# A change to a kernel

A Trainium2 kernel in Tile. Each change is traced through the code before it is run; then its result is given, and at the end why.

## The inputs

From the reference program:

~~~python
D_MODEL = 1024
BATCH = 1
SEQ = 1024
DEPTH = 1
DEC_BATCH = 1
DEC_SEQ = 512
PAST_LEN = 128
HEAD_DIM = 64
N_HEADS = D_MODEL // HEAD_DIM
NA_HEADS = N_HEADS // 2
DIL_HEADS = N_HEADS - NA_HEADS
NA_WIDTH = NA_HEADS * HEAD_DIM
DIL_WIDTH = DIL_HEADS * HEAD_DIM
QKV_WIDTH = 3 * (NA_WIDTH + DIL_WIDTH)
D_FF = -(-8 * D_MODEL // (3 * 256)) * 256
GRID_W = 64
NA_ROWS = 8
NA_COLS = 16
NA_KEY_COLS = 2 * NA_COLS
DIL_PATTERNS = ((128, 1), (512, 4), (2048, 16))
RMS_EPS = 1e-6
NEG = -1e30
kernel_name = "hymba_style_natten_dilated_encoder"
_first_inputs = setup_inputs
_narrow_inputs = setup_inputs
_drawn_inputs = setup_inputs
def setup_inputs(seed: int = 0) -> dict:
    key = jax.random.key(seed)
    ks = jax.random.split(key, 14)
    nrm = lambda k_, shp, sc: jax.random.normal(k_, shp, jnp.float32) * sc
    gain = lambda k_, n: 1.0 + 0.01 * jax.random.normal(k_, (DEPTH, n), jnp.float32)
    return {
        "x_prompt": jax.random.normal(ks[0], (BATCH, SEQ, D_MODEL), jnp.float32),
        "x_sample": jax.random.normal(ks[1], (DEC_BATCH, DEC_SEQ, D_MODEL), jnp.float32),
        "w_in": nrm(ks[2], (DEPTH, D_MODEL, QKV_WIDTH), D_MODEL ** -0.5),
        "rpb": nrm(ks[3], (DEPTH, NA_HEADS, 2 * NA_ROWS - 1, 2 * NA_COLS - 1), 0.02),
        "g_attn": gain(ks[4], D_MODEL),
        "g_na": gain(ks[5], NA_WIDTH),
        "g_dil": gain(ks[6], DIL_WIDTH),
        "w_out": nrm(ks[7], (DEPTH, D_MODEL, D_MODEL), D_MODEL ** -0.5),
        "g_ffn": gain(ks[8], D_MODEL),
        "w_gate": nrm(ks[9], (DEPTH, D_MODEL, D_FF), D_MODEL ** -0.5),
        "w_up": nrm(ks[10], (DEPTH, D_MODEL, D_FF), D_MODEL ** -0.5),
        "w_down": nrm(ks[11], (DEPTH, D_FF, D_MODEL), D_FF ** -0.5),
        "g_final": 1.0 + 0.01 * jax.random.normal(ks[12], (D_MODEL,), jnp.float32),
    }
def setup_inputs(seed=0):
    import zlib
    import numpy as np
    out = dict(_first_inputs(seed))
    spreads = {}
    factors = {'rpb': 5.59, 'g_attn': 4.668, 'g_na': 8.0, 'g_dil': 8.0, 'g_ffn': 8.0, 'g_final': 5.756}
    for name, (base, spread) in spreads.items():
        noise = np.random.default_rng([zlib.crc32(name.encode()), seed]).standard_normal(out[name].shape)
        drawn = base * np.exp(spread * noise) if base else spread * noise
        out[name] = __import__('jax').numpy.asarray(drawn.astype(out[name].dtype))
    for name, factor in factors.items():
        out[name] = (out[name] * factor).astype(out[name].dtype)
    return out
def setup_inputs(seed=0):
    out = dict(_narrow_inputs(seed))
    wider = {'g_na': 6.29, 'g_dil': 6.28, 'g_ffn': 4.8, 'g_final': 6.5}
    for name, times in wider.items():
        mean = out[name].mean()
        out[name] = (mean + times * (out[name] - mean)).astype(out[name].dtype)
    return out
def setup_inputs(seed=0):
    import zlib
    import numpy as np
    out = dict(_drawn_inputs(seed))
    spreads = {}
    factors = {}
    for name, (base, spread) in spreads.items():
        noise = np.random.default_rng([zlib.crc32(name.encode()), seed]).standard_normal(out[name].shape)
        drawn = base * np.exp(spread * noise) if base else spread * noise
        out[name] = __import__('jax').numpy.asarray(drawn.astype(out[name].dtype))
    for name, factor in factors.items():
        out[name] = (out[name] * factor).astype(out[name].dtype)
    return out
~~~

## The kernel

This version passes the check below. Parts that the changes do not touch are left out, as marked.

~~~python
import math
from contextlib import ExitStack
import concourse.bass as bass
import concourse.tile as tile
from concourse import mybir
from concourse._compat import with_exitstack
F32 = mybir.dt.float32
F32R = mybir.dt.float32r
F16 = mybir.dt.float16
I32 = mybir.dt.int32
AF = mybir.ActivationFunctionType
ALU = mybir.AluOpType
# ... lines 13 to 15 left out
P = 128
D = 1024
NK = D // P
DFF = 2816
NFF = DFF // P
HD = 64
TS, TP = 512, 1024
NT = (TS + TP) // P
RPB = 15 * 31
PAD = 144
NA = 23
BIG = 1e30
SHIFT = 14.0 * math.log(2.0)
EPS = 1e-6
BW = 1600
LAG = 3
DF = 0.8
SQ = 4
TL = 3
NO = 4
TB, P16, PTB = 3, 4, 3
BANKS = dict(mm=("mm", 3), sc=("sc", 3), pv=("pv", 2))
ON_POOL = (1, 3, 5, 7)
SQUARES = (0, 0, 0, 1, 1, 0, 1, 1)
SY = 11
ORDER = (2, 0, 1)
class Stream:
    def __init__(self, name, T, x, xT, row0):
        self.name, self.T, self.x, self.xT, self.row0 = name, T, x, xT, row0
        self.nq = T // P
        self.nch = T // 512
        self.rows = T // 64
        self.krows = 12 if T == TP else 8
# ... lines 49 to 55 left out
):
    nc = tc.nc
    S = Stream("s", TS, x_sample, xT_sample, 0)
    R = Stream("p", TP, x_prompt, xT_prompt, TS)
    cst = ctx.enter_context(tc.tile_pool(name="cst", bufs=1))
    small = ctx.enter_context(tc.tile_pool(name="small", bufs=6))
    wp = tc.alloc_tile_pool(name="wp", bufs=1)
    dram = ctx.enter_context(tc.tile_pool(name="dram", bufs=1, space=DRAM))
    kinds = dict(BANKS)
    psum = [tc.alloc_tile_pool(name="ps", bufs=2, space=PSUM)]
    def bank(kind, name, n=512):
        tag, bufs = kinds[kind]
# ... lines 68 to 73 left out
    gn = cst.tile([P, 2, NK], F32, name="gn")
# ... lines 75 to 78 left out
    for st in (S, R):
        for g in "ab":
            o_d[st.name, g] = dram.tile([st.T, 512], F32, name=f"o_{g}{st.name}")
    x2_d = dram.tile([TS + TP, D], F32, name="x2_d")
    def rsqrt_ops(ss, n, inv, out=None, kind="rq", bufs=3):
        x, z, y = (small.tile([P, n], F32, tag=kind + c, name=kind + c, bufs=bufs) for c in "xzy")
        v = nc.vector
        yield v.tensor_scalar(out=x, in0=ss, scalar1=inv, scalar2=EPS, op0=ALU.mult, op1=ALU.add)
# ... lines 87 to 104 left out
    def split(hi, lo, src, eng=None, scale=None):
        eng = eng or nc.vector
        if scale is None:
            return (nc.scalar.activation(hi, src, AF.Copy),
                    eng.tensor_tensor(out=lo, in0=src, in1=hi.bitcast(F32), op=ALU.subtract))
        return (nc.scalar.activation(hi, src, AF.Copy, scale=scale),
                eng.scalar_tensor_tensor(out=lo, in0=src, scalar=scale, in1=hi.bitcast(F32), op0=ALU.mult,
                                         op1=ALU.subtract))
    units, raws, ready = [], {}, {}
    def w_load(i, eng=None):
        if i < len(units) and i not in raws and i not in ready:
            raw = wp.tile([P, NK, P], F32, tag="wraw", name="wraw", bufs=2)
            (eng or nc.gpsimd).dma_start(out=raw, in_=units[i].rearrange("(k p) f -> p k f", p=P))
            raws[i] = raw
    def w_split(i):
# ... lines 120 to 129 stand in the diff
        for (ah, al, bh, bl) in ops:
            for a, b in ((ah, bh), (ah, bl), (al, bh)):
                latest[0] = nc.tensor.matmul(out=out, lhsT=a, rhs=b, start=first and i == 0, stop=i == last,
                                              skip_group_check=not first)
                i += 1
                if i % 6 == 0:
                    yield
    agenda = []
    def after(n, fn):
        agenda.append([n, fn])
    def tick():
        for e in list(agenda):
# ... lines 142 to 145 left out
    def flush():
        while agenda:
            agenda.pop(0)[1]()
    def run(gen):
        for _ in gen:
# ... lines 151 to 153 left out
    for st, g, c in pairs:
        for which in ORDER:
            col = (0 if g == "a" else 1536) + 512 * which + c * P
            units.append(w_in[:, col:col + P])
    n_in = len(units)
    hp = tc.alloc_tile_pool(name="hp", bufs=2)
    ra = tc.alloc_tile_pool(name="ra", bufs=2)
    rb = tc.alloc_tile_pool(name="rb", bufs=2, side="right")
    def sumsq(xt, junk):
        ss = small.tile([P, 1], F32, tag="ss", name="ss")
        nc.scalar.activation(junk, xt, AF.Square, accum_out=ss)
        return ss
    def transposed(src, dst, k0):
        pt = bank("mm", "pt")
        for k in range(4):
            nc.tensor.transpose(out=pt[:, k * P:(k + 1) * P], in_=src[:, (k0 + k) * P:(k0 + k + 1) * P],
                                identity=ident)
        dst(pt)
    def transposed_whole(src, put, tag="dn"):
        pts = [bank(tag, "pt2") for _ in range(2)]
        for k in range(NK):
            nc.tensor.transpose(out=pts[k // 4][:, k % 4 * P:(k % 4 + 1) * P], in_=src[:, k * P:(k + 1) * P],
# ... lines 176 to 185 stand in the diff
        ins = load.dma_start(out=z, in_=src)
        if behind is not None:
            tc.add_manual_dep(ins.ins, behind.ins.name, mybir.DependencyInfo(
                mybir.DependencyClass.Sync, mybir.DependencyReason.DATA), reason="room for the chunk")
        return z
    def prompt_sums(c, tags):
        ss = small.tile([P, 4], F32, tag="ssx", name="ssx", bufs=2)
        xs = []
        def load():
            for n, tag in enumerate(tags):
                xs.append(room(tag, "x_sq"))
                yield nc.sync.dma_start(out=xs[n], in_=R.x[(4 * c + n) * P:(4 * c + n + 1) * P, :])
        def add():
            for n, x in enumerate(xs):
                nc.scalar.activation(x, x, AF.Square, accum_out=ss[:, n:n + 1])
                yield
        return ss, load(), add()
    def sample_sums():
        ss = small.tile([P, 2, 4], F32, tag="sss", name="sss", bufs=1)
        for n in range(4):
            for h in range(2):
                z = half_tile(nc.gpsimd, S.x[n * P:(n + 1) * P, h * 512:(h + 1) * 512])
                nc.scalar.activation(z, z, AF.Square, accum_out=ss[:, h, n:n + 1])
                yield
        nc.vector.tensor_tensor(out=ss[:, 0], in0=ss[:, 0], in1=ss[:, 1], op=ALU.add)
        rsqrt(ss[:, 0], 4, 1.0 / D, out=rs_x[:, 0])
        yield
    def row_room(kind):
        return bank(kind, "row"), rb.tile([P, 512], F32, tag="p16", name="dgs", bufs=P16)
# ... lines 215 to 222 left out
    def h_room(st, c):
        hT[st.name, c] = (hp.tile([P, NK, 512], F32R, tag="hth", name="hth"),
                          hp.tile([P, NK, 512], F32R, tag="htl", name="htl"))
        return hT[st.name, c]
    def h_put(h, xs, row, pool=()):
# ... lines 228 to 231 left out
        for k in range(NK):
            nc.scalar.activation(h[0][:, k], xs[k], AF.Copy)
            if k + 1 < NK:
                scaled(k + 1)
            (nc.gpsimd if k in pool else nc.vector).tensor_tensor(out=h[1][:, k], in0=xs[k], in1=h[0][:, k].bitcast(F32), op=ALU.subtract)
            yield
    def x_load(c, tags):
        for n, tag in enumerate(tags):
            xt = room(tag, "xt")
            for j in range(2):
                x, k = xt[:, j * 512:(j + 1) * 512], 2 * n + j
                nc.sync.dma_start(out=x, in_=R.xT[k * P:(k + 1) * P, c * 512:(c + 1) * 512])
                yield x
    def sample_prep():
# ... lines 246 to 249 left out
        for k in range(NK):
            xs.append(half_tile(nc.gpsimd, S.xT[k * P:(k + 1) * P, :], behind))
# ... lines 252 to 259 left out
    def bias_load():
        for t in range(3):
            f = rb.tile([P, NA + 1, 32], F32, tag="p16", name="bias_e", bufs=P16)
# ... lines 263 to 268 left out
    def bias_rows(loaded):
        for t, f in enumerate(loaded):
            nc.vector.tensor_tensor(out=f[:, :NA], in0=f[:, NA:].to_broadcast([P, NA, 32]), in1=f[:, :NA],
                                    op=ALU.subtract)
# ... lines 273 to 276 left out
    tabs = [rb.tile([P, 768], F32, tag=f"taba{i}", name=f"taba{i}", bufs=1) for i in range(2)]
# ... lines 278 to 296 left out
    def qkv(pi):
        st, g, c = pairs[pi]
        T = st.T
        nx = T + (256 if g == "b" and st.nch == 2 else 0)
        res = {}
        base = 3 * pi
        own = [slice(0, 64), slice(64, 128)]
        def proj(which, ch):
            u = base + ORDER.index(which)
            w_split(u)
            wh, wl = ready[u]
            if u + 1 < n_in:
                w_load(u + 1)
            hh, hl = hT[st.name, ch]
# ... lines 311 to 317 stand in the diff
                    if u + 2 < n_in:
                        w_load(u + 2)
                if i == 3:
                    (q_put, k_put, v_put)[which](ch, acc)
                yield
        def dst(z, ch):
            if g == "a":
                return z[:, T - (ch + 1) * 512: T - ch * 512]
# ... lines 326 to 334 stand in the diff
            if ch == 0:
                res["vT"] = ra.tile([P, T], F32, tag="vT", name="vT", bufs=1)
            nc.scalar.activation(dst(res["vT"], ch), rev(acc), AF.Copy)
            if ch == st.nch - 1:
                after(2, v_scale)
        def v_scale():
            am = small.tile([P, 1], F32, tag="am", name="am", bufs=2)
            ex = small.tile([P, 1], F32, tag="ex", name="ex", bufs=2)
            res["sc"] = sc = small.tile([P, 1], F32, tag="sc", name="vsc")
            nc.vector.tensor_reduce(out=am, in_=res["vT"], axis=AX, op=ALU.max, apply_absolute_value=True)
# ... lines 345 to 347 left out
            nc.vector.tensor_scalar(out=sc.bitcast(I32), in0=ex.bitcast(I32), scalar1=-1.0,
                                    scalar2=float(267 << 23), op0=ALU.mult, op1=ALU.add)
            res["dg"] = dg = ra.tile([P, P], F32, tag="dg", name="dg", bufs=1)
            nc.vector.tensor_scalar(out=dg, in0=ident, scalar1=ex, scalar2=2.0 ** -27, op0=ALU.mult, op1=ALU.mult)
            after(1, v_high)
        def v_high():
            vT, sc = res["vT"], res["sc"]
            if g == "b":
                res["vn"] = rb.tile([P, 2, nx // P, P], F16, tag="vnb", name="vnb", bufs=1)
                res["v"] = [res["vn"][:, i] for i in range(2)]
                res["v16"] = [rb.tile([P, nx], F16, tag="p16", name=f"v16_{i}", bufs=P16) for i in range(2)]
                nc.scalar.activation(res["v16"][0][:, :T], vT, AF.Copy, scale=sc)
                after(2, v_low_b)
            else:
                m = 4 * st.rows * 32 // P
                res["vn"] = rb.tile([P, 2, m, P], F16, tag="vna", name="vna", bufs=1)
                res["v"] = [res["vn"][:, i] for i in range(2)]
                v_high_a(0)
        def v_low_b():
            vT, sc, (hi, lo) = res["vT"], res["sc"], res["v16"]
            nc.vector.scalar_tensor_tensor(out=lo[:, :T], in0=vT, scalar=sc, in1=hi[:, :T],
                                           op0=ALU.mult, op1=ALU.subtract)
            for i, z in enumerate((hi, lo)):
                if nx > T:
                    borders(z)
                nc.sync.dma_start_transpose(out=res["v"][i], in_=z)
            v_undo()
        def v_high_a(half):
            vT, sc = res["vT"], res["sc"]
            parts = [rb.tile([P, 2, st.rows * 32], F16, tag="p16", name=f"va{i}", bufs=P16) for i in range(2)]
            vv = vT.rearrange("p (r c) -> p r c", c=64)
            srcs = []
            for n in range(2):
                c0 = (32, 24, 8, 0)[2 * half + n]
                o0, o1 = (z[:, n, :].rearrange("p (r c) -> p r c", c=32) for z in parts)
                nc.scalar.activation(o0, vv[:, :, c0:c0 + 32], AF.Copy, scale=sc)
                srcs.append((o0, o1, vv[:, :, c0:c0 + 32]))
            def low():
                for o0, o1, src in srcs:
                    nc.vector.scalar_tensor_tensor(out=o1, in0=src, scalar=sc, in1=o0,
                                                   op0=ALU.mult, op1=ALU.subtract)
                m = 2 * st.rows * 32 // P
                for i in range(2):
                    nc.sync.dma_start_transpose(out=res["v"][i][:, half * m:(half + 1) * m],
                                                in_=parts[i].rearrange("p n t -> p (n t)"))
                if half == 0:
                    v_high_a(1)
                else:
                    v_undo()
            after(2, low)
        def v_undo():
            up = bank("pv", "up", P)
            nc.tensor.matmul(out=up, lhsT=ones, rhs=res["dg"], start=True, stop=True)
            undo = ra.tile([P, P], F32, tag="undo", name="undo")
            nc.scalar.activation(undo, up, AF.Copy)
            res["undo"] = undo
        def k_put(ch, acc):
            if ch == 0:
                if st is S:
                    z = rb.tile([P, 2, T], F32R, tag="ka", name="ka", bufs=3)
# ... lines 408 to 425 stand in the diff
                if st is S:
                    z = ra.tile([P, 2, T], F32R, tag="qa", name="qa", bufs=4)
                    res["q"] = [z[:, i] for i in range(2)]
                else:
                    res["q"] = [ra.tile([P, T], F32R, tag="qa", name=f"qa{i}", bufs=4) for i in range(2)]
            z = [q[:, ch * 512:(ch + 1) * 512] for q in res["q"]]
            src = acc
            if g == "b":
                z = [q.rearrange("p (c j) -> p c j", c=4) for q in z]
                src = acc.rearrange("p (j c) -> p c j", c=4)
            for i in range(2):
                nc.scalar.activation(z[i][own[i]], src[own[i]], AF.Copy, scale=-0.125)
            def low():
                for i in range(2):
                    nc.vector.scalar_tensor_tensor(out=z[i][own[1 - i]], in0=src[own[i]], scalar=-0.125,
                                                   in1=z[i][own[i]].bitcast(F32), op0=ALU.mult, op1=ALU.subtract)
            after(2, low)
        done[pi] = res
        if pi == 0:
            rest = opening(proj)
            for _ in rest:
                yield
            return
        if pi == len(order) - 1:
            def late():
                for _ in range(SY):
                    yield
                yield from sample_prep()
            extra, by_chunk = late(), True
        elif pi == SQ:
            extra, by_chunk = sample_sums(), False
        elif pi == len(pairs) - 1:
# ... lines 458 to 460 left out
        turns = [(which, ch) for which in ORDER for ch in range(st.nch)]
        if by_chunk:
            turns.sort(key=lambda z: z[1])
        for which, ch in turns:
            for _ in proj(which, ch):
                next(extra, None)
                yield
        for _ in extra:
            yield
    def opening(proj):
# ... lines 471 to 487 left out
                tick()
            next(g, None)
        def turns(put, others):
            for k in range(NK):
                next(put)
                others(k)
                if k % 2:
# ... lines 495 to 501 stand in the diff
            nc.sync.dma_start(out=ident, in_=ident_d)
            slices = x_load(0, ("qa", "qa", "qa", "qa"))
            xs = [next(slices), next(slices)]
            w_load(0, nc.sync)
            w_load(1, nc.sync)
            first = row_room("sc")
            next(adds)
            next(adds)
            spread(first, rsqrt(ss[:, :2], 2, 1.0 / D))
# ... lines 511 to 514 left out
            row = spread(first, rsqrt(ss[:, 2:], 2, 1.0 / D), 2)
            ss, load, adds = prompt_sums(1, squares)
            for _ in range(3):
                next(load)
                xs += [next(slices), next(slices)]
            next(load)
            root = rsqrt_ops(ss, 4, 1.0 / D, out=rs_x[:, 1])
            def others(k):
                for _ in range(SQUARES[k]):
                    next(adds)
# ... lines 525 to 531 stand in the diff
            row = spread(row_room("sc"), rs_x[:, 1])
            b = turns(h_put(h1, ys, row, ON_POOL), lambda k: None)
            alone(proj(1, 0), [[], [], [lambda: next(b)], []])
            follow(b, [proj(2, 1), proj(0, 1)], [[], [], [], []])
            alone(proj(1, 1), [[]] * 4)
        yield
    done = {}
    class Block:
        pass
    heads = {}
    def blocks_of(pi):
        st, g, c = pairs[pi]
        out = []
        for i in range(2):
            seq = range(st.nq) if g == "b" or st.nch == 1 else (0, 4, 1, 5, 2, 6, 3, 7)
            for j, b in enumerate(seq):
                k = Block()
                k.pi, k.i, k.b, k.j = pi, i, b, j
                out.append(k)
        return out
    def tables(k):
        st, g, c = pairs[k.pi]
        h = 2 * c + k.i
        key = ("b", k.pi, h) if g == "b" else ("a", k.pi, h, 0 if st.nch == 1 else (0, 1, 1, 2)[k.b % 4])
        if key in heads:
            return heads[key]
        if g == "b":
            wd = BW if st.nch == 2 else 896
            tab = rb.tile([P, wd], F32, tag="tabb", name="tabb", bufs=2)
            nc.gpsimd.dma_start(out=tab, in_=tabb_d[h, :, :wd])
        else:
            tab = load_bias(st, h, key[3])
        heads[key] = tab
        return tab
    def scores(k):
        st, g, c = pairs[k.pi]
# ... lines 568 to 593 stand in the diff
                                two(tab[:, o:o + P], P + (3 - n) * 32), slice(512, 768)))
                k.vt += [(1 - rr) * 4 + n, 8 + rr]
        else:
            c0 = (32, 24, 8, 0)[n]
            r0 = (4 - 4 * rr) if st.nch == 2 else 0
# ... lines 599 to 605 stand in the diff
    def two(ap, stride):
        return bass.AP(tensor=ap.tensor, offset=ap.offset, ap=[ap.ap[0], [stride, 2], [1, P]])
    def softmax(k):
        n = k.n
        k.t = t = ra.tile([P, n], F32, tag="t", name="t", bufs=TB)
        mt = 3e38
        for src, tab, z in k.parts:
            o = t[:, z] if len(src.shape) == 2 else t[:, z].rearrange("p (a b) -> p a b", a=2)
            m1 = small.tile([P, 1], F32, tag="mt", name="mt")
            nc.vector.tensor_tensor_reduce(out=o, in0=src, in1=tab, scale=1.0, scalar=mt,
                                           op0=ALU.add, op1=ALU.min, accum_out=m1)
            mt = m1
        if k.j % 4 == 0:
            heads["den"] = small.tile([P, 4, 1], F32, tag="den", name="den", bufs=4)
        k.den4 = heads["den"]
        k.den = k.den4[:, k.j % 4]
        nc.scalar.activation(t, t, AF.Exp, bias=mt, scale=-1.0, accum_out=k.den)
        k.p16 = rb.tile([P, 2, n], F16, tag="p16", name="p16", bufs=P16)
        nc.scalar.activation(k.p16[:, 0], t, AF.Copy, scale=16384.0)
    def low_part(k):
        n = k.n
        nc.vector.scalar_tensor_tensor(out=k.p16[:, 1], in0=k.t, scalar=16384.0, in1=k.p16[:, 0],
                                       op0=ALU.mult, op1=ALU.subtract)
        k.pT = rb.tile([P, 2 * n // P, P], F16, tag="pT", name="pT", bufs=PTB)
        nc.sync.dma_start_transpose(out=k.pT, in_=k.p16.rearrange("p a t -> p (a t)"))
    def values(ks):
        pv = bank("pv", "pv", 2 * P).rearrange("p (b i d) -> p b i d", b=2, i=2)
        for n, k in enumerate(ks):
            m = len(k.vt)
            vh = k.r["v"][0]
            for j, v in enumerate(k.vt):
                both = dict(out=pv[:, n], lhsT=k.pT[:, j], rhs=k.r["vn"][:, :, v, k.hs])
                low = dict(out=pv[:, n, 0], lhsT=k.pT[:, m + j], rhs=vh[:, v, k.hs])
                for i, one in enumerate((low, both) if j == m - 1 else (both, low)):
                    nc.tensor.matmul(start=j + i == 0, stop=j + i == m, **one)
        ks[1].pv = pv
    def head_out(k):
        d = o_d[k.st.name, k.g][:, k.h * HD:(k.h + 1) * HD]
        j = k.j % 4
        if j == 1:
            heads["o"] = ra.tile([P, 4, HD], F32, tag="ob", name="ob")
        ob = heads["o"]
        nc.vector.tensor_reduce(out=ob[:, j - 1:j + 1], in_=k.pv.rearrange("p b i d -> p b d i"), axis=AX, op=ALU.add)
        if j < 3:
            return
        nc.vector.reciprocal(out=k.den4, in_=k.den4)
        undo = k.r["undo"][:, k.hs].rearrange("p (b d) -> p b d", b=1)
        for z in (k.den4.to_broadcast([P, 4, HD]), undo.to_broadcast([P, 4, HD])):
            nc.gpsimd.tensor_tensor(out=ob, in0=ob, in1=z, op=ALU.mult)
        if k.g == "a" and k.st is R:
            d = d.rearrange("(r a p) d -> p r a d", r=2, a=4)
            for r in range(2):
                nc.gpsimd.dma_start(out=d[:, r, k.j // 4 * 2:k.j // 4 * 2 + 2], in_=ob[:, r::2])
        else:
            nc.gpsimd.dma_start(out=d[k.b // 4 * 512:k.b // 4 * 512 + 512].rearrange(
                "(b p) d -> p b d" if k.g == "a" else "(p b) d -> p b d", b=4), in_=ob)
    out_tiles = [(R, b) for b in range(R.nq)] + [(S, b) for b in range(S.nq)]
    oT = {}
    def out_pre(i):
        if i >= len(out_tiles):
            return
        st, b = out_tiles[i]
        o = room("qa", "o_in") if i < NO else late.tile([P, D], F32, tag="o_in", name="o_in", bufs=3)
# ... lines 669 to 684 stand in the diff
            nc.scalar.activation(o[:, z], o[:, z], AF.Copy, scale=rs[:, gi:gi + 1])
# ... lines 686 to 696 stand in the diff
                                               pt.rearrange("p (k t) -> p k t", k=4)), k0)
        else:
            transposed_whole(o, lambda n, pt: split(oh[:, 4 * n:4 * n + 4], ol[:, 4 * n:4 * n + 4], pt))
        oT[i] = (oh, ol, xt)
    def out_mm(i, wo):
        oh, ol, xt = oT.pop(i)
        for z in (slice(0, 512), slice(512, 1024)):
            acc = bank("mm", "acc2")
            yield from mm3(acc, [(oh[:, k], ol[:, k], wo[0][k // 4][:, k % 4, z], wo[1][k // 4][:, k % 4, z])
                                 for k in range(NK)])
            nc.vector.tensor_tensor(out=xt[:, z], in0=acc, in1=xt[:, z], op=ALU.add)
        ss = sumsq(xt, oh.rearrange("p k t -> p (k t)"))
        rsqrt(ss, 1, 1.0 / D, out=rs2[:, i:i + 1])
        (nc.sync if i < NO else nc.gpsimd).dma_start(out=x2_d[i * P:(i + 1) * P, :], in_=xt)
    def load_wo(half):
        wo = st_out.setdefault("wo", ([], []))
        hi = hp.tile([P, 4, D], F32R, tag="hth", name="wo_h")
        lo = hp.tile([P, 4, D], F32R, tag="htl", name="wo_l")
        wo[0].append(hi)
        wo[1].append(lo)
        for k in range(4):
            r0 = (half * 4 + k) * P
            raw = wp.tile([P, D], F32, tag="wraw", name="wo_raw", bufs=2)
            nc.gpsimd.dma_start(out=raw, in_=w_out[r0:r0 + P, :])
            split(hi[:, k], lo[:, k], raw, scale=gn[:, 1, half * 4 + k:half * 4 + k + 1])
            yield
    def out_early():
        yield from load_wo(0)
        for _ in range(4):
# ... lines 726 to 735 left out
    def out_tile(i, ahead):
        for j, _ in enumerate(out_mm(i, st_out["wo"])):
# ... lines 738 to 744 left out
    def out_first():
        yield from out_start()
        for i in range(NO):
            yield from out_tile(i, NO)
    class Dense:
        def __init__(self, gen, total):
            self.gen, self.total, self.spent = gen, total, 0
        def upto(self, share):
            while self.gen is not None and self.spent < share * self.total:
# ... lines 754 to 760 left out
            flush()
    pipe, owed = [], []
    def interleave(pi, dense):
        blocks = blocks_of(pi)
        n = len(blocks)
        tables(blocks[0])
        scores(blocks[0])
        for j, k in enumerate(blocks):
            if j + 1 < n:
                scores(blocks[j + 1])
            dense.upto((j + DF) / n)
            softmax(k)
            pipe.append(k)
            while owed:
                head_out(owed.pop())
            if j % 2 == 0 and len(pipe) > LAG:
                values(pipe[:2])
                owed.append(pipe[1])
                del pipe[:2]
            if len(pipe) > 1:
# ... lines 781 to 786 left out
    bias_rows(list(bias_load()))
    flush()
    for pi in range(len(pairs)):
        if pi + 1 < len(pairs):
            dense = Dense(qkv(pi + 1), 12 * pairs[pi + 1][0].nch)
        else:
            dense = Dense(out_first(), 11 + 8 * NO)
        interleave(pi, dense)
    while owed:
        head_out(owed.pop())
    low_part(pipe[-1])
    while pipe:
# ... lines 799 to 801 left out
    ra.release()
    rb.release()
    psum[0].release()
    psum[0] = ctx.enter_context(tc.tile_pool(name="ps2", bufs=2, space=PSUM, reuse_waits="tile"))
    kinds.update(mm=("mm", 2), y=("y", 2), z=("z", 2), dn=("dn", 2))
    CH = 768
    HC = CH // 2
    CT = CH // P
    HT = CT // 2
    NP = NFF // 2
    rq = ctx.enter_context(tc.tile_pool(name="rq", bufs=1, side="right", reuse_waits="tile"))
    hA = tc.alloc_tile_pool(name="hA", bufs=1, side="right", reuse_waits="tile")
    fA = tc.alloc_tile_pool(name="fA", bufs=1, side="right", reuse_waits="tile")
    late = tc.alloc_tile_pool(name="late", bufs=2, side="right", reuse_waits="tile")
    hid_d = [dram.tile([P, 7 * HT, NP, P], F32, name=f"hid_d{ck}") for ck in range(2)]
    raw = {}
    def raw_tile(ck, b, pool, tag, bufs, banks):
        th, col = divmod(b, HT)
        if col == 0:
            for kh in range(2):
                raw[kh, th] = rq.tile([P, 4, HC], F32, tag=f"q{kh}{th}", name=f"q{kh}{th}")
        i = ck * CT + b
        xh = pool.tile([P, D], F32, tag=tag, name="xh2", bufs=bufs)
# ... lines 825 to 827 left out
        def put(kh, pt):
            dst = raw[kh, th][:, :, col * P:(col + 1) * P]
            if kh == 0:
                nc.scalar.activation(dst, pt, AF.Copy)
            else:
                nc.vector.tensor_copy(out=dst, in_=pt)
        transposed_whole(xh, put, banks)
    hpool, hsum = {}, {}
    def h_sum(n, eng=nc.gpsimd):
        hi = hpool[n].tile([P, 4, HC], F32R, tag=f"h{n}h", name=f"h{n}h")
        lo = hpool[n].tile([P, 4, HC], F32R, tag=f"h{n}l", name=f"h{n}l")
        b11, b12, b21, b22 = raw[0, 0], raw[0, 1], raw[1, 0], raw[1, 1]
# ... lines 840 to 842 left out
        if n == 1:
            src = b11
            if eng is nc.vector:
                mix(b12, b22, b12, ALU.subtract)
        elif n == 6:
            src = mix(b11, b12, b11, ALU.add)
        elif n == 5:
            src = mix(b12, b22, b11, ALU.subtract)
        elif n == 4:
            src = mix(b21, b21, b11, ALU.subtract)
        else:
            src = {2: b21, 7: b12, 3: b22}[n]
        nc.scalar.activation(hi, src, AF.Copy)
        nc.vector.tensor_tensor(out=lo, in0=src, in1=hi.bitcast(F32), op=ALU.subtract)
        hsum[n] = (hi, lo)
# ... lines 858 to 860 left out
    g_f = rq.tile([P, D], F32, tag="gf", name="g_f")
    nc.gpsimd.dma_start(out=g_f, in_=g_ffn.partition_broadcast(P))
    wraw, wsum = {}, {}
# ... lines 864 to 868 left out
        pool, bufs = (fA, a) if n % (a + b) < a else (fB[0], b)
        return pool.tile([P, 4, P], dt, tag=tag, name=tag, bufs=bufs)
    fB = []
    def fw_load(u, old=False):
        if u < len(steps):
            f = steps[u][1]
            wraw[u] = []
            for w in (w_gate, w_up):
                if old:
                    t = wp.tile([P, NK, P], F32, tag="wraw", name="fraw0", bufs=2)
                else:
                    t = fB[0].tile([P, NK, P], F32, tag="fraw", name="fraw", bufs=3)
                nc.sync.dma_start(out=t, in_=w[:, f * P:(f + 1) * P].rearrange("(k p) f -> p k f", p=P))
                wraw[u].append(t)
    def w_sum(u):
        if u >= len(steps):
            while True:
                yield
        g, up = wraw.pop(u)
# ... lines 888 to 890 left out
        def parts(n, src):
            hi, lo = turned("fhi", F32R, 4, 4), turned("flo", F32R, 4, 4)
            nc.scalar.activation(hi, src, AF.Copy)
            nc.vector.tensor_tensor(out=lo, in0=src, in1=hi.bitcast(F32), op=ALU.subtract)
            wsum[u, n] = (hi, lo)
# ... lines 896 to 901 left out
        add(s2, s1, a11, ALU.subtract)
# ... lines 903 to 906 left out
        if u == 0:
            yield
            g, up = wraw.pop(u)
            a11, a12, a21, a22 = g[:, :4], g[:, 4:], up[:, :4], up[:, 4:]
        s3 = temp()
        add(s3, a11, a21, ALU.subtract)
# ... lines 913 to 916 left out
        add(s4, a12, s2, ALU.subtract)
# ... lines 918 to 925 left out
    out_pre(NO)
    out_pre(NO + 1)
    out_norm(NO)
    out_tr(NO)
    for i in range(NO, NT):
        run(out_tile(i, NT))
        if 4 <= i < 10:
            raw_tile(0, i - 4, late, "xh", 1, "yz"[i % 2])
# ... lines 934 to 942 left out
    late.release()
    hp.release()
    wp.release()
    fB.append(tc.alloc_tile_pool(name="fB", bufs=1, reuse_waits="tile"))
# ... lines 947 to 950 left out
    def half(tag, bufs):
        return fp.tile([P, HC], F32, tag=tag, name=tag, bufs=bufs)
    sums, a12, a21 = {}, {}, {}
    def gate_up(u, extra=None):
# ... lines 955 to 959 left out
        part = {n: a[:, n - 1] for n in range(1, 8)}
        fw_load(u + 2)
        nxt = w_sum(u + 1)
        x, y, z = (bank(tag, tag + "acc", HC) for tag in ("mm", "y", "z"))
        v = nc.vector
        for n in SEQ:
            acc = {1: x, 2: x, 6: y, 7: y, 4: y, 5: z, 3: z}[n]
            (wh, wl), (hh, hl) = wsum.pop((u, n)), hsum[n]
            run(mm3(acc, [(wh[:, k], wl[:, k], hh[:, k], hl[:, k]) for k in range(4)], first=n in (1, 6, 5)))
            if n == 1:
                p1 = half("p1", 1)
                nc.scalar.activation(p1, x, AF.Copy)
            elif n == 6:
                u2 = half("u2", 1)
                v.tensor_tensor(out=u2, in0=y, in1=p1, op=ALU.add)
            elif n == 2:
                sl1 = half("sl", 2)
                nc.scalar.activation(sl1, x, AF.Silu)
            elif n == 7:
                u3 = half("u3", 1)
                v.tensor_tensor(out=u3, in0=y, in1=p1, op=ALU.add)
            elif n == 5:
                c22 = half("c", 3)
                v.tensor_tensor(out=c22, in0=z, in1=u3, op=ALU.add)
            elif n == 4:
                c21 = half("c", 3)
                v.tensor_tensor(out=c21, in0=y, in1=p1, op=ALU.add)
                t1 = half("a12", 1) if odd else part[3]
                v.tensor_tensor(out=t1, in0=c21, in1=sl1, op=ALU.mult)
            else:
                c12 = half("c", 3)
                v.tensor_tensor(out=c12, in0=z, in1=u2, op=ALU.add)
                sl2 = half("sl", 2)
                nc.scalar.activation(sl2, c12, AF.Silu)
                t2 = part[4] if odd else half("a21", 1)
# ... lines 995 to 1001 left out
        A11, A12, A21, A22 = part[3], t1, a21[0], part[4]
        for n, p, q, op in ((5, A11, A12, ALU.add), (6, A21, A11, ALU.subtract), (2, A21, A22, ALU.add),
                            (1, A11, A22, ALU.add), (7, A12, A22, ALU.subtract)):
            nc.gpsimd.tensor_tensor(out=part[n], in0=p, in1=q, op=op)
# ... lines 1006 to 1012 left out
    def quads(n, j):
        return {1: ((0, 0), (1, 1), ALU.add), 2: ((0, 0),), 3: ((0, 1), (1, 1), ALU.subtract),
                4: ((1, 0), (0, 0), ALU.subtract), 5: ((1, 1),), 6: ((0, 0), (0, 1), ALU.add),
                7: ((1, 0), (1, 1), ALU.add)}[n]
    def quad(dst, j, r, c):
        nc.sync.dma_start(out=dst, in_=w_down[(2 * j + r) * P:(2 * j + r + 1) * P, c * 512:(c + 1) * 512])
    def piece_parts(n, j, src):
        slot = made["piece"] % (PA + PB)
        made["piece"] += 1
        pool, bufs = (dpool["a"], PA) if slot < PA else (dpool["b"], PB)
        hi = pool.tile([P, 512], F32R, tag="dhi", name="dhi", bufs=bufs)
        lo = pool.tile([P, 512], F32R, tag="dlo", name="dlo", bufs=bufs)
        nc.scalar.activation(hi, src, AF.Copy)
        nc.vector.tensor_tensor(out=lo, in0=src, in1=hi.bitcast(F32), op=ALU.subtract)
        pieces[n, j] = (hi, lo)
    def piece(n, j):
        p, *q = quads(n, j)
        src = dpool["b"].tile([P, 512], F32, tag="wq", name="wq", bufs=6)
# ... lines 1031 to 1036 left out
    def left(m):
# ... lines 1038 to 1041 left out
        slot = made["left"] % 4
        made["left"] += 1
        if slot < 2:
            hi, lo = (rq.tile([P, NP, P], F32R, tag=f"q{i}{slot}", name=f"left{i}") for i in range(2))
        else:
            hi, lo = (dpool["b"].tile([P, NP, P], F32R, tag=f"left{i}", name=f"left{i}", bufs=2) for i in range(2))
        raw_lo = lo.bitcast(F32)
        nc.sync.dma_start(out=raw_lo, in_=hid_d[ck][:, (n - 1) * HT + c])
        nc.scalar.activation(hi, raw_lo, AF.Copy)
        nc.vector.tensor_tensor(out=lo, in0=raw_lo, in1=hi.bitcast(F32), op=ALU.subtract)
        lefts[n, b] = (hi, lo)
    early = []
    def ahead(n):
        if n == 1:
            left(0)
            left(1)
            for i in range(3):
                t = fB[0].tile([P, NK * P], F32, tag="fraw", name="wq2", bufs=3)
                for h in range(2):
                    quad(t[:, h * 512:(h + 1) * 512], 2 * i + h, 0, 0)
                    early.append(t[:, h * 512:(h + 1) * 512])
        elif n == 2:
            hA.release()
            dpool["a"] = ctx.enter_context(tc.tile_pool(name="dA", bufs=1, side="right", reuse_waits="tile"))
# ... lines 1066 to 1076 left out
    for u, (ck, f) in enumerate(steps):
        extra = None
        if f == NFF - 1:
            extra = ahead if ck else h_sum
            if not ck:
                nc.gpsimd.tensor_tensor(out=raw[0, 1], in0=raw[1, 1], in1=raw[0, 1], op=ALU.subtract)
# ... lines 1083 to 1090 left out
    dpool["b"] = dl = ctx.enter_context(tc.tile_pool(name="dl", bufs=1, reuse_waits="tile"))
    xs, squares = {}, {}
# ... lines 1093 to 1105 left out
    def square(i, h):
        if h == 0 or i not in squares:
            squares[i] = squares.get(i) or dl.tile([P, 2], F32, tag="ssf", name="ssf", bufs=NT)
        junk = dl.tile([P, 512], F32, tag="junk", name="junk3", bufs=2)
        nc.scalar.activation(junk, xs[i][:, h * 512:(h + 1) * 512], AF.Square, accum_out=squares[i][:, h:h + 1])
    def finish(i, last=False):
        ss, x = squares.pop(i), xs[i]
        nc.vector.tensor_tensor(out=ss[:, 0:1], in0=ss[:, 0:1], in1=ss[:, 1:2], op=ALU.add)
        rs = rsqrt(ss[:, 0:1], 1, 1.0 / D)
        dst = y_prompt[i * P:(i + 1) * P, :] if i < 8 else y_sample[(i - 8) * P:(i - 7) * P, :]
# ... lines 1116 to 1122 left out
    for m, (n, b) in enumerate(down):
# ... lines 1124 to 1127 left out
        acc = bank(("mm", "y", "z", "dn")[m % 4], "acc3")
        hh, hl = lefts.pop((n, b))
# ... lines 1130 to 1149 left out
def constants():
# ... lines 1151 to 1172 left out
    tabb = np.concatenate(cols, axis=2).astype(np.float32)
# ... lines 1174 to 1205 left out
_OUTS = [((TS, D), "float32"), ((TP, D), "float32")]
def kernel(**inputs):
# ... lines 1208 to 1214 left out
    for name, a in layout(inputs).items():
        arrays[f"in_{name}_dram"] = a
        args.append(nc.dram_tensor(f"in_{name}_dram", a.shape, _mybir.dt.from_np(a.dtype), kind="ExternalInput").ap())
    for i, (shape, dtype) in enumerate(_OUTS):
        dt = _mybir.dt.from_np(_np.dtype(dtype))
        args.append(nc.dram_tensor(f"out_{i}_dram", shape, dt, kind="ExternalOutput").ap())
# ... lines 1221 to 1223 left out
    ys, yp = (r.results[0][f"out_{i}_dram"] for i in range(len(_OUTS)))
    return unrows(yp), unrows(ys)
~~~

## The check

Each version is built for the chip and then run in the instruction-level simulator with its race detector on. The run must end, and the outputs must be finite and agree with the reference within bounds. A version can fail by a data race, a semaphore race, a deadlock, NaN or inf, wrong values, a read of memory that it has not written, or a refusal by the build. The simulator fills memory that was never written with NaN and refuses most reads of bytes that still belong to an earlier tile. Tile gives a tile its slot at its first write; tiles of one tag take their slots in the order in which the code first writes them, while other ready work may be reordered; a deadlock over slots is found when the kernel is built.

## Change 1, to the kernel above

~~~diff
--- before.py
+++ after.py
@@ -120,10 +120,17 @@
         if i < len(units) and i not in ready:
             w_load(i)
             raw = raws.pop(i)
-            hi = wp.tile([P, NK, P], F32R, tag="whi", name="whi", bufs=3)
-            lo = wp.tile([P, NK, P], F32R, tag="wlo", name="wlo", bufs=3)
-            split(hi, lo, raw, nc.gpsimd if i < n_in else nc.vector)
-            ready[i] = (hi, lo)
+            if i == 2:
+                z = [[pool.tile([P, 4, P], F32R, tag=tag, name="w2" + tag, bufs=bufs) for _ in range(2)]
+                     for pool, tag, bufs in ((ra, "t", TB), (rb, "pT", PTB))]
+                for j in range(2):
+                    split(z[0][j], z[1][j], raw[:, 4 * j:4 * j + 4], nc.gpsimd)
+                ready[i] = [[z[n][k // 4][:, k % 4] for k in range(NK)] for n in range(2)]
+                return
+            hi = wp.tile([P, NK, P], F32R, tag="whi", name="whi", bufs=2)
+            lo = wp.tile([P, NK, P], F32R, tag="wlo", name="wlo", bufs=2)
+            split(hi, lo, raw, nc.gpsimd)
+            ready[i] = [[z[:, k] for k in range(NK)] for z in (hi, lo)]
     latest = [None]
     def mm3(out, ops, first=True):
         i, last = 0, 3 * len(ops) - 1
@@ -176,10 +183,14 @@
                                 identity=ident)
         for i, pt in enumerate(pts):
             put(i, pt.rearrange("p (k t) -> p k t", k=4))
-    hT, st_out = {}, {}
+    hT, st_out, halves = {}, {}, {}
+    klow = [rb.tile([P, TP + 256], F32R, tag=f"kl{i}", name=f"kl{i}", bufs=1) for i in range(3)]
+    for i, z in enumerate(klow):
+        nc.gpsimd.memset(z[slice(0, 64) if i else slice(64, 128)].bitcast(F32), 0.0)
     def room(tag, name):
-        pool, bufs, n = {"qa": (ra, 4, D), "vT": (ra, 1, D), "vna": (rb, 1, D), "ka": (rb, 3, D),
-                         "tabb": (rb, 2, BW), "kbb": (rb, 1, TP + 256)}[tag]
+        if tag in halves:
+            return halves[tag]
+        pool, bufs, n = {"qa": (ra, 4, D), "vT": (ra, 1, D), "ka": (rb, 3, D), "tabb": (rb, 2, BW)}[tag]
         return pool.tile([P, n], F32, tag=tag, name=name, bufs=bufs)[:, :D]
     def half_tile(load, src, behind=None):
         z = ra.tile([P, 512], F32, tag="t", name="xhalf", bufs=TB)
@@ -311,7 +322,7 @@
             if which == 0:
                 hh, hl = (z.rearrange("p k (q n c) -> p k n q c", q=8, n=4) for z in (hh, hl))
             acc = bank("pv" if pi == 0 and which == 1 else "mm", "acc")
-            for i, _ in enumerate(mm3(acc, [(wh[:, k, :], wl[:, k, :], hh[:, k], hl[:, k]) for k in range(NK)])):
+            for i, _ in enumerate(mm3(acc, [(wh[k], wl[k], hh[:, k], hl[:, k]) for k in range(NK)])):
                 if i == 1 and ch == st.nch - 1:
                     if u + 1 < n_in:
                         w_split(u + 1)
@@ -326,9 +337,9 @@
             return z[:, ch * 512:(ch + 1) * 512].rearrange("p (k u) -> p k u", k=4)
         def rev(acc):
             return acc[:, ::-1] if g == "a" else acc.rearrange("p (u k) -> p k u", k=4)
-        def borders(z):
-            out = z[:, T:].rearrange("p (r k e) -> p r k e", r=2, k=4)
-            src = z[:, :T].rearrange("p (r k u) -> p r k u", r=2, k=4)
+        def borders(z, part=slice(0, P)):
+            out = z[part, T:].rearrange("p (r k e) -> p r k e", r=2, k=4)
+            src = z[part, :T].rearrange("p (r k u) -> p r k u", r=2, k=4)
             nc.vector.tensor_copy(out=out[:, 0], in_=src[:, 1, :, 0:32])
             nc.vector.tensor_copy(out=out[:, 1], in_=src[:, 0, :, 96:128])
         def v_put(ch, acc):
@@ -408,18 +419,20 @@
                     res["k"] = [z[:, i] for i in range(2)]
                 else:
                     res["k"] = [rb.tile([P, nx], F32R, tag="ka", name=f"ka{i}", bufs=3) for i in range(2)]
-                res["kb"] = rb.tile([P, nx], F32R, tag="kb" + g, name="kb", bufs=1)
-            ka, kb = res["k"], res["kb"]
+                res["kl"] = [klow[0][:, :nx], klow[1 + pi % 2][:, :nx]]
+            ka, kl = res["k"], res["kl"]
             for i in range(2):
                 for o in (own[i], own[1 - i]):
                     nc.scalar.activation(dst(ka[i], ch)[o], rev(acc[own[i]]), AF.Copy)
             def low():
                 for i in range(2):
-                    nc.vector.tensor_tensor(out=dst(kb, ch)[own[i]], in0=rev(acc[own[i]]),
+                    nc.vector.tensor_tensor(out=dst(kl[i], ch)[own[i]], in0=rev(acc[own[i]]),
                                             in1=dst(ka[i], ch)[own[i]].bitcast(F32), op=ALU.subtract)
                 if ch == st.nch - 1 and nx > T:
-                    for z in (*ka, kb):
+                    for z in ka:
                         borders(z)
+                    for i in range(2):
+                        borders(kl[i], own[i])
             after(2, low)
         def q_put(ch, acc):
             if ch == 0:
@@ -495,7 +508,9 @@
                     yield
         with tc.manual_schedule(engines={mybir.EngineType.Activation, mybir.EngineType.DVE, mybir.EngineType.PE}):
             h0, h1 = h_room(R, 0), h_room(R, 1)
-            squares = ("ka", "ka", "vT", "kbb")
+            both = rb.tile([P, 2, D], F32, tag="vna", name="x_both", bufs=1)
+            halves.update(v0=both[:, 0], v1=both[:, 1])
+            squares = ("ka", "ka", "vT", "v1")
             ss, load, adds = prompt_sums(0, squares)
             for _ in load:
                 pass
@@ -525,7 +540,7 @@
             a = turns(h_put(h0, xs, row), others)
             next(a)
             w_split(1)
-            ys = list(x_load(1, ("tabb", "tabb", "vna", "ka")))
+            ys = list(x_load(1, ("tabb", "tabb", "v0", "ka")))
             follow(a, [proj(2, 0), proj(0, 0)], [[], [], [lambda: w_split(2)], []])
             for _ in root:
                 pass
@@ -568,26 +583,26 @@
         r = done[k.pi]
         T = st.T
         k.r, k.st, k.g, k.h = r, st, g, 2 * c + k.i
-        k.hs = hs = slice(64 * k.i, 64 * k.i + 64)
-        qh, kh, kl = r["q"][k.i], r["k"][k.i], r["kb"]
+        k.hs = slice(64 * k.i, 64 * k.i + 64)
+        qh, kh, kl = r["q"][k.i], r["k"][k.i], r["kl"][k.i]
         rr, n = divmod(k.b, 4)
         qs = slice(k.b * P, (k.b + 1) * P)
         tab = tables(k)
         sc = bank("sc", "sc")
         def qk(out, kx, lx):
             nc.tensor.matmul(out=out, lhsT=qh[:, qs], rhs=kx, start=True, stop=False)
-            nc.tensor.matmul(out=out, lhsT=qh[hs, qs], rhs=lx, start=False, stop=True)
+            nc.tensor.matmul(out=out, lhsT=qh[:, qs], rhs=lx, start=False, stop=True)
         if g == "b":
             x0 = (3 - n) * P
             half = slice(rr * 512, (rr + 1) * 512)
-            qk(sc[:, :512], kh[:, half], kl[hs, half])
+            qk(sc[:, :512], kh[:, half], kl[:, half])
             k.n = 512
             k.parts = [(sc[:, :512], tab[:, x0:x0 + 512], slice(0, 512))]
             k.vt = [rr * 4 + j for j in range(4)]
             if st.nch == 2:
                 a, e = (1 - rr) * 512 + n * P, T + rr * P
                 sc = bank("sc", "sc2")
-                qk(sc[:, :256], two(kh[:, a:a + P], e - a), two(kl[hs, a:a + P], e - a))
+                qk(sc[:, :256], two(kh[:, a:a + P], e - a), two(kl[:, a:a + P], e - a))
                 k.n = 768
                 o = 896 + rr * 352
                 k.parts.append((sc[:, :256].rearrange("p (a b) -> p a b", a=2),
@@ -599,7 +614,7 @@
             k.n = nk = st.krows * 32
             t = tab[:, (0, 1, 1, 2)[n] if st.nch == 1 else rr, :]
             kv, klv = (z.rearrange("p (r c) -> p r c", c=64)[:, r0:r0 + st.krows, c0:c0 + 32] for z in (kh, kl))
-            qk(sc[:, :nk], kv, klv[hs])
+            qk(sc[:, :nk], kv, klv)
             k.parts = [(sc[:, :nk], t, slice(0, nk))]
             j0 = n * (st.rows * 32 // P) + r0 // 4
             k.vt = [j0 + j for j in range(nk // P)]
@@ -669,16 +684,15 @@
         for gi, g in enumerate("ab"):
             nc.sync.dma_start(out=o[:, gi * 512:(gi + 1) * 512], in_=o_d[st.name, g][b * P:(b + 1) * P, :])
         ss = small.tile([P, 2], F32, tag="ss2", name="ss2")
-        oh = wp.tile([P, NK, P], F32R, tag="whi", name="oh", bufs=3)
-        junk = oh.rearrange("p k t -> p (k t)")
         for gi in range(2):
-            nc.scalar.activation(junk[:, gi * 512:(gi + 1) * 512], o[:, gi * 512:(gi + 1) * 512], AF.Square,
-                                 accum_out=ss[:, gi:gi + 1])
-        oT[i] = (o, oh, ss)
+            junk = (ra.tile([P, 512], F32, tag="t", name="junk", bufs=TB) if i < NO else
+                    late.tile([P, 512], F16, tag="junk", name="junk2", bufs=1))
+            nc.scalar.activation(junk, o[:, gi * 512:(gi + 1) * 512], AF.Square, accum_out=ss[:, gi:gi + 1])
+        oT[i] = (o, ss)
     def out_norm(i):
         if i not in oT:
             return
-        o, oh, ss = oT[i]
+        o, ss = oT[i]
         rs = rsqrt(ss, 2, 1.0 / 512, kind="ro", bufs=2)
         for gi in range(2):
             z = slice(gi * 512, (gi + 1) * 512)
@@ -686,11 +700,11 @@
     def out_tr(i):
         if i not in oT:
             return
-        o, oh, ss = oT[i]
+        o, ss = oT[i]
         st, b = out_tiles[i]
         xt = room("ka", "x_res") if i < NO else late.tile([P, D], F32, tag="x_res", name="x_res")
         nc.sync.dma_start(out=xt, in_=st.x[b * P:(b + 1) * P, :])
-        ol = wp.tile([P, NK, P], F32R, tag="wlo", name="ol", bufs=3)
+        oh, ol = (wp.tile([P, NK, P], F32R, tag=tag, name="o" + tag, bufs=2) for tag in ("whi", "wlo"))
         if i < NO:
             for k0 in (0, 4):
                 transposed(o, lambda pt: split(oh[:, k0:k0 + 4], ol[:, k0:k0 + 4],
~~~

### Trace

**Step 1. Inventory.**
- `w_split`: unit 2 moves to two half tiles in `ra` tag `t` and two in `rb` tag `pT`. Other units keep `whi`/`wlo`, now `bufs=2` where 3 stood. The low part is always on GpSimd. `ready[i]` becomes lists of eight slices.
- `klow`: three `[P, 1280]` F32R tiles in `rb`, each with a memset half. `room` gains `halves` and loses `vna` and `kbb`.
- `proj`: indexes `wh[k], wl[k]`.
- `borders`: a partition argument.
- `k_put`: writes `kl[i]` in `klow[0]` or `klow[1 + pi % 2]`, with no `kb` tile.
- Opening: one `vna` tile gives `v0` and `v1`.
- `scores`: the low product uses all 128 rows.
- `out_pre`/`out_tr`: separate junk tiles; `oh` is allocated in `out_tr`.

**Step 2. Unit 2.** With `ORDER = (2, 0, 1)`, unit 2 is the k weight of pair 0. `z[0]` holds both hi halves and `z[1]` both lo halves, and `ready` takes `z[n][k // 4][:, k % 4]`: k=0 gives half 0 column 0, k=3 half 0 column 3, k=7 half 1 column 3. Each half is 4*128*4 = 2048 bytes, under the 3072 that a 768-column fp32 `t` or a 12*128 fp16 `pT` takes. Two of three slots are used per tag. Later `t` and `pT` tiles come from softmax, after the opening. Both split operands are in SBUF, so GpSimd may read them. Indices and sizes agree.

**Step 3. Low keys.** Are the other head's rows really zero? `klow[0]` is cleared in rows 64-127 and receives head 0 in rows 0-63. `klow[1]` and `klow[2]` are cleared in rows 0-63 and receive head 1 in rows 64-127. `k_put` and `borders(kl[i], own[i])` write only `own[i]`. The added half of the product is q-low times 0, so the sum is unchanged. The columns reach 1280, which covers `nx`. The memset goes through `.bitcast(F32)` on bytes that a float32r matmul then reads. The Trainium skill does not say whether a build check objects to that, so this stays a small open risk.

**Step 4. One `klow[0]` for all pairs.** Could pair pi+1 overwrite it in program order before head 0 of pair pi is scored? For two R pairs n=16 and the total is 24. In the usual order the first k put comes at advance 20. In chunk order it comes at advance 12, and `dense.upto((7 + 0.8) / 16)` asks for 11.7, so it falls in j=7, with `low` another two ticks away. By then `scores(blocks[8])` has been traced, and blocks 0-7 are head 0. Every head-0 read therefore precedes the write in the code, and Tile orders the reuse. Head 1 alternates between two tiles. No stale read arises here.

**Step 5. Opening.** `both` is 8192 bytes; a `vna` value tile for R is 2*16*128*2 = 8192 bytes, the same. `v1` is loaded again for chunk 1 after the chunk-0 sums have fed `rsqrt(ss[:, 2:])`, so the order in code is write, read, write, read. `v0` is written by `x_load(1, ...)` and read by `h_put(h1, ...)`, which must finish before `proj(2, 1)` can. A later `vna` tile follows both. This closes, apart from the unprinted `follow` lines.

**Step 6. Space.** `rb` loses 4096 + 5120 and gains 3*5120, a net +6144 bytes. `wp` loses 2*4096 = 8192. The attention phase shrinks by 2048. `late` gains a 1024-byte junk tile while `wp` is 8192 smaller. Nothing outgrows its room.

**Step 7. Two weight slots, ordinary order.** Do the live units fit two slots? Tiles in `whi` are units 0, 1, 3, 4, 5, ..., since unit 2 is elsewhere. In `proj(1, 1)` of pair 0, `w_split(3)` takes unit 0's slot, whose last reader `proj(2, 1)` is earlier. In an ordinary R pair the turns are v0 v1 q0 q1 k0 k1. The split of u+1 comes in the last chunk of u, when u-1 is finished. Two slots suffice there.

**Step 8. Two weight slots, chunk order.** For `pi == len(order) - 1` the code sets `extra, by_chunk = late(), True`, then `turns.sort(key=lambda z: z[1])`. The definition of `order` is left out. This branch runs `sample_prep` ahead of the S pairs, and chunk order makes a difference only with `nch == 2`, so the pair is read as the last R pair. Its turns are (2,0), (0,0), (1,0), (2,1), (0,1), (1,1). Call the units B, B+1, B+2.

- (2,0): unit B is already split, in slot s. No lookahead split runs, because `ch == st.nch - 1` is false.
- (0,0): `w_split(B+1)` takes the other slot, freed by the previous pair's last q unit or k unit.
- (1,0): `w_split(B+2)` needs a third tile. Both slots are held: slot s by B, and the other by B+1, which (0,1) still reads.
- (2,1): `wh, wl = ready[u]` returns unit B again, so B's readers go on until this turn.

Thus the first write of B+2's `hi` waits for the matmuls of turn (2,1). The original three buffers held exactly B, B+1 and B+2.

**Step 9. Can reordering escape it?** Might the scheduler run turn (2,1) before (1,0)? Both write `bank(... "mm", "acc")`, since `pi` is not 0. Tiles of one tag get their first write in code order. The `acc` of (1,0) must be first written before the `acc` of (2,1). That first write is a matmul with `lhsT=wh[0]` of unit B+2. The cycle is:
- `acc` of (1,0) needs the split of B+2;
- that split needs B's slot in `whi`;
- B's release needs every matmul of (2,1);
- those need their `acc`, which comes after the `acc` of (1,0).

A free third `mm` bank does not help, because the first writes are ordered. The same cycle stands on `wlo`. Moving unit 2 away helped only pair 0, and nothing in the diff changes these turns.

**Step 10. Output phase.** `oT[i] = (o, ss)` is unpacked to match in `out_norm` and `out_tr`, and `out_tr` stores `(oh, ol, xt)` as before. The fp16 junk is write-only in SBUF and `accum_out` stays F32. With `oh` and `ol` taken together and `bufs=2`, two tiles can be in flight. The lookahead lines are left out and this place is reached later anyway.

**Step 11. Weighing.** The key and opening rewrites hold. The slot cycle of steps 8 and 9 is independent of timing, and Tile finds it while building the schedule, before any value is computed. The remaining doubts are the unseen definition of `order` and a possible builder objection to the bitcast memset. The forecast is a deadlock over `whi`/`wlo` slots in the last prompt pair.

Verdict before the run: it deadlocks (chance of passing: 6 in 100).

### Result

The version deadlocked.

~~~text
DeadlockException: Deadlock detected!
Tile tabb_5779 (needed by I-5780, InstDMACopy from kernel.py::576) is waiting for a slot of tag 'tabb' (without tag= or offset=, a tile's tag is its name) of pool 'rb' (bufs=2); all of that tag's slots are held by tabb_4511, tabb_4761.
Tile whi_4733 (needed by I-4735, InstActivation from kernel.py::108) is waiting for a slot of tag 'whi' (without tag= or offset=, a tile's tag is its name) of pool 'wp' (bufs=2); all of that tag's slots are held by whi_4442, whi_4602.
Tile wraw_5193 (needed by I-5194, InstDMACopy from kernel.py::117) is waiting for a slot of tag 'wraw' (without tag= or offset=, a tile's tag is its name) of pool 'wp' (bufs=2); all of that tag's slots are held by wraw_4606, wraw_4737.
Tile sc2_4820 (needed by I-4821, InstMatmult from kernel.py::593) is waiting for a slot of tag 'sc' of pool 'ps' (bufs=3); all of that tag's slots are held by sc2_4766, sc_4763, sc_4817.
If the tiles on a line above must be live at the same time, raise bufs= for their tag or give some of them another tag.
  line 1235, in kernel: with _tile.TileContext(nc, schedule_with_timeline_sim=True) as tc:
~~~

## Why change 1 failed

Another version passed the same check. Against the failing version (the hunks that bear on the fault; 8 others are left out):

~~~diff
--- before.py
+++ after.py
@@ -120,17 +120,10 @@
         if i < len(units) and i not in ready:
             w_load(i)
             raw = raws.pop(i)
-            if i == 2:
-                z = [[pool.tile([P, 4, P], F32R, tag=tag, name="w2" + tag, bufs=bufs) for _ in range(2)]
-                     for pool, tag, bufs in ((ra, "t", TB), (rb, "pT", PTB))]
-                for j in range(2):
-                    split(z[0][j], z[1][j], raw[:, 4 * j:4 * j + 4], nc.gpsimd)
-                ready[i] = [[z[n][k // 4][:, k % 4] for k in range(NK)] for n in range(2)]
-                return
-            hi = wp.tile([P, NK, P], F32R, tag="whi", name="whi", bufs=2)
-            lo = wp.tile([P, NK, P], F32R, tag="wlo", name="wlo", bufs=2)
-            split(hi, lo, raw, nc.gpsimd)
-            ready[i] = [[z[:, k] for k in range(NK)] for z in (hi, lo)]
+            hi = wp.tile([P, NK, P], F32R, tag="whi", name="whi", bufs=3)
+            lo = wp.tile([P, NK, P], F32R, tag="wlo", name="wlo", bufs=3)
+            split(hi, lo, raw, nc.gpsimd if i < n_in else nc.vector)
+            ready[i] = (hi, lo)
     latest = [None]
     def mm3(out, ops, first=True):
         i, last = 0, 3 * len(ops) - 1
~~~

Line 108 with pool `wp` is the split in `w_split`. The change gives `whi` and `wlo` `bufs=2`, while the chunk-ordered pair (`turns.sort(key=lambda z: z[1])`) needs three weight units at once.

Call its units B (v), B+1 (q) and B+2 (k). The turns are (2,0), (0,0), (1,0), (2,1), (0,1), (1,1). The ids fit: whi_4442 is likely B, whi_4602 B+1 and whi_4733 B+2. wraw_4606 and wraw_4737 follow the two splits, and wraw_5193 comes only with (1,1).

B+2 waits for B's slot. B is read until (2,1), whose `mm` bank may be first written only after the bank of (1,0), and (1,0) needs B+2. That is the cycle. The ordering rule is the check's statement on tags, and the slot counts are in the message.

The `sc`, `tabb` and `wraw` lines are likely consequences. For `sc`, half tiles of tag `t` from `sample_prep`, placed behind a matmul, would stop the later softmax tiles. Part of that function is left out, so this link is unproved.

The repair restores `bufs=3` for both tags in `w_split`, which cures the cycle: B, B+1 and B+2 each get a slot. Three slots also protected the earlier passing kernel. The other hunks of the repair are not printed, so nothing is said of them here.

On a chip. The build stops while the instructions are being ordered, so no program exists and nothing reaches a chip.

The trace in hindsight. Steps 8 and 9 decided it, and the message names the same tag, pool and two holders. No step that the forecast rests on is false, but step 2 is too narrow: later tiles of tag `t` come also from `half_tile` and from the junk of `out_pre`, not only from softmax. Recounted: halves of 2048 bytes in 3072-byte slots, `both` 8192 bytes, `rb` +6144 against `wp` -8192, the k put at advance 12 and 11.7 asked at j=7 all stand.

Step 8 rested on the left-out `order`, reading the pair as the last prompt one; the uneven ids (131 from whi_4602 to whi_4733, 456 from wraw_4737 to wraw_5193) support chunk order. Step 5 left `follow` open. Step 3's doubt about the bitcast memset is not fully settled by what is printed: the build reached the scheduling without objecting to it. The three-tile `klow` and the fp16 junk were not run to the end. No second fault was named.

To carry over. When a change lowers `bufs` of a tag filled by a lookahead, count the live tiles under every loop order the code can choose, including a sorted one that returns to an earlier unit. Then check whether an ordered first write in another tag, here the `mm` bank, closes a cycle.
